# A change to a kernel

A Trainium2 kernel in raw Bass. Each change is traced through the code before it is run; then its result is given, and at the end why.

## The inputs

From the reference program:

~~~python
D_MODEL = 1024
BATCH = 1
SEQ = 1024
DEPTH = 1
BRANCH_WIDTH = D_MODEL // 2
N_BRANCHES = 3
GM_CHUNK = 128
GM_GROUPS = 8
GM_GROUP_DIM = BRANCH_WIDTH // GM_GROUPS
DN_HEADS = 4
DN_HEAD_DIM = BRANCH_WIDTH // DN_HEADS
DN_CHUNK = 64
CONV_WIDTH = 4
SB_HEADS = 8
SB_HEAD_DIM = BRANCH_WIDTH // SB_HEADS
SB_BLOCK = 128
D_FF = 4 * D_MODEL
NORM_EPS = 1e-6
PROJ_SIZES = (BRANCH_WIDTH, BRANCH_WIDTH, BRANCH_WIDTH, BRANCH_WIDTH, BRANCH_WIDTH, BRANCH_WIDTH, DN_HEADS, DN_HEADS, BRANCH_WIDTH, BRANCH_WIDTH, BRANCH_WIDTH, N_BRANCHES * D_MODEL)
P_IN = 9 * BRANCH_WIDTH + 2 * DN_HEADS + N_BRANCHES * D_MODEL
kernel_name = "hybrid_gated_gmlp_deltanet_stickbreaking"
_drawn_inputs = setup_inputs
def setup_inputs(seed: int = 0) -> dict:
    key = jax.random.key(seed)
    ks = jax.random.split(key, 16)
    f32 = jnp.float32
    nrm = lambda k, shp: jax.random.normal(k, shp, f32)
    x = nrm(ks[0], (BATCH, SEQ, D_MODEL))
    norm_g = 1.0 + 0.05 * nrm(ks[1], (DEPTH, 4, D_MODEL))
    w_in = nrm(ks[2], (DEPTH, D_MODEL, P_IN)) * D_MODEL ** -0.5
    b_in = 0.01 * nrm(ks[3], (DEPTH, P_IN))
    sgu_ln_g = 1.0 + 0.05 * nrm(ks[4], (DEPTH, BRANCH_WIDTH))
    sgu_ln_b = 0.01 * nrm(ks[5], (DEPTH, BRANCH_WIDTH))
    w_spatial = nrm(ks[6], (DEPTH, GM_GROUPS, GM_CHUNK, GM_CHUNK)) * GM_CHUNK ** -0.5
    b_spatial = 1.0 + 0.05 * nrm(ks[7], (DEPTH, GM_GROUPS, GM_CHUNK))
    conv_w = nrm(ks[8], (DEPTH, CONV_WIDTH, 3 * BRANCH_WIDTH)) * CONV_WIDTH ** -0.5
    a_log = jnp.log(jax.random.uniform(ks[9], (DEPTH, DN_HEADS), f32, 1.0, 16.0))
    dt = jnp.exp(jax.random.uniform(ks[10], (DEPTH, DN_HEADS), f32, float(np.log(1e-3)), float(np.log(1e-1))))
    dt_bias = dt + jnp.log(-jnp.expm1(-dt))
    dn_norm_g = 1.0 + 0.05 * nrm(ks[11], (DEPTH, DN_HEAD_DIM))
    w_branch = nrm(ks[12], (DEPTH, N_BRANCHES, BRANCH_WIDTH, D_MODEL)) * BRANCH_WIDTH ** -0.5
    w_out = nrm(ks[13], (DEPTH, D_MODEL, D_MODEL)) * D_MODEL ** -0.5
    w_ff1 = nrm(ks[14], (DEPTH, D_MODEL, D_FF)) * D_MODEL ** -0.5
    w_ff2 = nrm(ks[15], (DEPTH, D_FF, D_MODEL)) * D_FF ** -0.5
    return {"x": x, "norm_g": norm_g, "w_in": w_in, "b_in": b_in,
            "sgu_ln_g": sgu_ln_g, "sgu_ln_b": sgu_ln_b, "w_spatial": w_spatial, "b_spatial": b_spatial,
            "conv_w": conv_w, "a_log": a_log, "dt_bias": dt_bias, "dn_norm_g": dn_norm_g,
            "w_branch": w_branch, "w_out": w_out, "w_ff1": w_ff1, "w_ff2": w_ff2}
def setup_inputs(seed=0):
    import zlib
    import numpy as np
    out = dict(_drawn_inputs(seed))
    spreads = {}
    factors = {'b_in': 4.605, 'sgu_ln_g': 4.056, 'sgu_ln_b': 8.0, 'b_spatial': 2.834, 'dn_norm_g': 2.815}
    for name, (base, spread) in spreads.items():
        noise = np.random.default_rng([zlib.crc32(name.encode()), seed]).standard_normal(out[name].shape)
        drawn = base * np.exp(spread * noise) if base else spread * noise
        out[name] = jnp.asarray(drawn.astype(out[name].dtype))
    for name, factor in factors.items():
        out[name] = (out[name] * factor).astype(out[name].dtype)
    return out
~~~

## The kernel

This version passes the check below. Parts that the changes do not touch are left out, as marked.

~~~python
import concourse.bass as bass
from concourse import mybir
from contextlib import ExitStack
import numpy as np
P = 128
D = 1024
S = 1024
KT = D // P
HALF = 512
BW = 512
EPS = 1e-6
NCH = S // P
# ... lines 13 to 21 left out
N_ST = 12
# ... lines 23 to 45 left out
def hybrid_decoder_layer(nc, xT, w_stream, w_bd, w_spT, cols_in, consts_in, outT):
# ... lines 47 to 54 left out
    qT = nc.dram_tensor("hidden_quarters", (7, 16, P, HALF), f32, kind="Internal").ap()
# ... lines 56 to 62 left out
    with top:
# ... lines 64 to 173 left out
        with outer:
# ... lines 175 to 177 left out
            sum_x1 = sb("sum_x1", [P, S])
            c_sq = [sb("c_sq", [P, HALF]), consts[:, C_LEV:C_LEV + 4, :].rearrange("p n c -> p (n c)")]
            f_t = [sb(f"f_t{s}", [P, HALF]) for s in range(2)]
# ... lines 181 to 198 left out
        root_out, root_x1, n_sq = sum_sq, sum_x1, f_t
# ... lines 200 to 227 left out
        gw_load, gu_load = sem("gw_load"), sem("gu_load")
# ... lines 229 to 236 left out
        dn_tt, dn_b = ([sem(f"{n}{g}") for g in range(2)] for n in ("dn_tt", "dn_b"))
# ... lines 238 to 242 left out
        z_ready, b_ready, keep_ready, p_ready, a_raw, a_ready = (
            sem(n) for n in ("z_ready", "b_ready", "keep_ready", "p_ready", "a_raw", "a_ready"))
        turned, at_read, av_done, av_read, masks_set = (
            sem(n) for n in ("turned", "at_read", "av_done", "av_read", "masks_set"))
        y_stored = [sem(f"y_stored{T}") for T in range(2)]
        g_load = [sem(f"g_load{r}") for r in range(2)]
# ... lines 249 to 252 left out
        g_masked = sem("g_masked")
        y1_ld, yc_ld = [sem(f"y1_ld{r}") for r in range(2)], [sem(f"yc_ld{k}") for k in range(4)]
        y1_hr, ya_hr, yc_hr = sem("y1_hr"), sem("ya_hr"), sem("yc_hr")
        y_lr = [sem(n) for n in ("y1_lr", "ya_lr", "yc_lr")]
        gate_ld = [sem(f"gate_ld{s}") for s in range(2)]
        gate_sig = [sem(f"gate_sig{s}") for s in range(2)]
        first_raw, x_first, first_up, first_low = g_load, gw_load, g_masked, g_root
        m_added, mh_ready, ml_ready = sem("m_added"), sem("mh_ready"), sem("ml_ready")
        x_ld = x1_back = x_in
        x1_st = [sem(f"x1_st{h}") for h in range(2)]
        o_sq, o_added, o_total, o_ln, o_root = (sem(n) for n in ("o_sq", "o_added", "o_total", "o_ln", "o_root"))
        c_scaled, x1_ready, c_squared, c_added, c_hi, c_lo = (
            sem(n) for n in ("c_scaled", "x1_ready", "c_squared", "c_added", "c_hi", "c_lo"))
        c_total, c_ln, c_root = sem("c_total"), sem("c_ln"), sem("c_root")
        f_sqr, f_hr, f_lr = sem("f_sqr"), sem("f_hr"), sem("f_lr")
        e_sq, e_added, e_total, e_ln, e_root = (sem(n) for n in ("e_sq", "e_added", "e_total", "e_ln", "e_root"))
        st_mm, st_hi, st_lo, st_sum, st_copy, st_add, st_f = z_ready, b_ready, keep_ready, p_ready, turned, av_done, a_ready
        MM0, HI0, LO0, SUM0, COPY0, ADD0, F0 = 96, 96, 96, 96, 96, 1 + 48, 96
# ... lines 271 to 277 stand in the diff
        old_ld, old_st, OLD0, old_sum, OLDSUM0 = yc_ld[2], yc_ld[3], 16, masks_set, 7
        c_up, c_low, CUP0 = hi_ready[0], lo_ready[0], 64
        ev_a, ev_d = bank_read
        e_scaled, out_ready, out_st = sem("e_scaled"), sem("out_ready"), sem("out_st")
        def tile_of(t, k):
            return t[:, ds(k, 1), :].rearrange("p k s -> p (k s)")
        def settle(eng):
            eng.sem_inc(apart, 1)
        def end_phase(eng, k):
            eng.drain().then_inc(phase, 1)
            eng.wait_ge(phase, 5 * k)
        def leave_phase(pe):
            pe.drain().then_inc(phase, 1)
        def load_weights(sp, n, s, back=0):
            sp.wait_ge(lo_ready[s], n)
            sp.dma_start(w_raw[s][:], w_stream[n - back, s]).then_inc(raw_loaded[s], 16)
        def split_hi(act, n, s, free=False):
            act.wait_ge(raw_loaded[s], 16 * n + 16)
# ... lines 296 to 322 left out
        def product_half(pe, n, s, hf, a_hi, a_lo, fills, ready=None):
# ... lines 324 to 347 left out
        def take_projection(act, n, s, hf, func, shift=0):
# ... lines 349 to 354 left out
        def store_projection(sp, n, s, early=False, shift=0):
# ... lines 356 to 363 left out
        def sp_block(sp, n, s, early=False):
# ... lines 365 to 404 left out
        class Beside:
            def __init__(self, n0, weights, funcs):
                self.n0, self.funcs, self.slot, self.at, self.sum = n0, funcs, 0, 0, 0.0
                self.weights, self.total, self.split = weights, 32 * len(funcs), 0
            def steps(self):
# ... lines 410 to 412 left out
                out = range(self.at, end)
                self.at = end
# ... lines 415 to 432 left out
        def dve_beside(dve, b, lag=0):
            b.steps()
            end = b.at if b.at == b.total else b.at - lag
# ... lines 436 to 488 left out
        for m in range(N_ST):
            SEQ += ([(m + 1, 1)] if m + 1 < N_ST else []) + [(m, 4), (m, 3)]
            SEQ += [(m + 1, p) for p in (2, 6, 5, 7)] if m + 1 < N_ST else []
        MM = {mp: MM0 + i + 1 for i, mp in enumerate(SEQ)}
# ... lines 493 to 495 left out
        EVENTS = {"11": 1, "22": 2, "21": 3, "12": 4}
# ... lines 497 to 499 left out
        def quarter(p, lower):
            a = act_lo if lower else act_hi
            if p in (5, 7, 4):
                return (q_lo if lower else q_hi)[(5, 7, 4).index(p)][:]
# ... lines 504 to 506 left out
        QP = {1: 0, 2: 1, 3: 2, 4: 3, 5: 4, 6: 5, 7: 6}
        PLACES = [[(0, 0), (2, 0), (4, 0), (6, 0), (0, 1), (2, 1), (4, 1)], [(1, 0), (3, 0), (5, 0), (1, 1), (3, 1), (5, 1), (6, 1)]]
        ROLES = {"11": 0, "22": 1, "21": 2, "12": 3, "t1": 4, "t2": 5, "t4": 6, "t3": 3}
        QUARTERS = {"11": 1, "21": 2, "22": 3, "t1": 5, "t3": 7, "t2": 6, "t4": 4}
        SUMS = {"t1": 1, "t3": 2, "t2": 3, "t4": 4}
        def mixed_half(b, hf):
            return mixed[:, b, HALF * hf:HALF * hf + HALF]
        def place(m, role):
            return mixed_half(*PLACES[m % 2][ROLES[role]])
# ... lines 516 to 520 left out
        SUM_OF = {c: SUM0 + 4 * N_ST + 1 + sum(x[0] in (5, 6, 7, 3) for x in CH[:c]) for c in range(N_CH) if CH[c][0] in (5, 6, 7, 3)}
# ... lines 522 to 525 left out
        at, users, counts = 0, [None] * 4, list(WLD0)
        for c, (p, np_, kq) in enumerate(CH):
            wide = 2 if p in (5, 7, 3) else 1
            at += at % 2 if wide == 2 else 0
            HALVES[c] = [(at + j) % 4 for j in range(wide)]
# ... lines 531 to 537 left out
            at += wide
# ... lines 539 to 542 left out
        def weight_slot(c, lower):
            j = c % 4
            return (w_lo if lower else w_hi)[j // 2][:, 4 * (j % 2):4 * (j % 2) + 4, :]
        def temp(c):
            p, np_, kq = CH[c]
            return mixed_half(2 * kq + 1, 0) if p == 5 else c_sq[kq % 2][:, 0:HALF]
        def temp_before(c):
            p, np_, kq = CH[c]
            same = [x for x in range(c) if CH[x][0] in (6, 7, 3) and CH[x][2] % 2 == kq % 2]
            return same[-1] if same else None
        def weight_source(c):
            return temp(c) if c in SUM_OF else raw_half(HALVES[c][0])
        def cell(p, kq, lower):
            if p in (2, 6, 4):
                return ((q_lo if lower else q_hi)[kq] if kq < 3 else (y_lo if lower else y_hi))[:]
            a = act_lo if lower else act_hi
            return a[:, 4 * (kq % 2):4 * (kq % 2) + 4, half_of(kq // 2)]
        def chain_bank(np_):
# ... lines 561 to 568 stand in the diff
        PREP.update({20 + j: [40 + j] for j in range(8)})
        for c in range(29, 37):
            PREP.setdefault(c, []).extend([48 + 2 * (c - 29), 49 + 2 * (c - 29)])
        PREP.update({c: [64 + 2 * (c - 57), 65 + 2 * (c - 57)] for c in range(57, 65)})
        PREP.update({65 + j: [80 + j] for j in range(16)})
# ... lines 574 to 585 stand in the diff
        SQUARES += [(7, 0, 97)] + [(2 * np_, 1, 101 + 4 * np_) for np_ in range(4)]
        FINISH = {100: 0, 101: 1, 103: 2, 104: 3, 106: 4, 107: 5, 109: 6, 110: 7}
        def st_source(m, s):
            g, t = 1 + m // 4, m % 4
            return w_stream[40 + 8 * g + 2 * s + t // 2, t % 2]
        def half_of(hf):
            return slice(HALF * hf, HALF * hf + HALF)
        def half_pass(n0):
            return [(b, n0 + b // 2, b % 2) for b in range(8)]
        def half_product(pe, n, s, hf, a_hi, a_lo, fills, ready=None):
            pe.wait_ge(lo_ready[s], n + 1)
            pe.wait_ge(bank_read[s], 1 + fills)
            t = half_of(hf)
            for k in range(KT):
                if ready is not None:
                    pe.wait_ge(*ready(k))
                nc.tensor.matmul(g_bank[s][:], w_hi[s][:, k, :], a_hi[:, k, t], start=(k == 0), stop=False)
                nc.tensor.matmul(g_bank[s][:], w_hi[s][:, k, :], a_lo[:, k, t], start=False, stop=False)
# ... lines 604 to 615 left out
        def _(sp):
# ... lines 617 to 632 left out
            for one in (*stored, dn_yst, *dn_taken, *y_stored, at_read, av_done, ml_ready, f_lr):
# ... lines 634 to 693 left out
            def load_v(r):
                sp.dma_start(g_v[:, 2 * r:2 * r + 2, :], pT[ROW_V[r]:ROW_V[r] + 2].rearrange("k p s -> p k s")).then_inc(g_load[r], 16)
# ... lines 696 to 703 left out
            for i in range(4):
                for b in range(6):
                    n, s = PAIR_DN + 3 * i + b // 2, b % 2
                    load_weights(sp, n + 1, s, back=-dn_shift(n + 1))
                    if b == 4 and i < 3:
                        for g in range(2):
                            sp.wait_ge(dn_taken[g], 1 + dn_use(i, DN_STAGES.index(f"y{N_LEV - 1}")))
# ... lines 711 to 770 left out
            def load_x1(r):
                hf, q = divmod(r, 4)
                t = half_of(hf)
                sp.dma_start(x_end[:, 2 * q:2 * q + 2, t], x1T[2 * q:2 * q + 2, :, t].rearrange("k p s -> p k s")).then_inc(x1_back[r], 16)
# ... lines 775 to 779 left out
                n = PAIR_OUT + 2 + r
                load_x(r)
                stream(n, n + 1, 0 if n < PAIR_OUT + 4 else 4)
            def store_hidden(e, row, hf):
                sp.wait_ge(f_sqr, e + 1)
                sp.dma_start(fT[row, :, half_of(hf)], f_t[e % 2][:]).then_inc(f_st[e % 2], 16)
            def load_st(m, s):
                sp.wait_ge(lo_ready[s], PAIR_ST + m)
                if m:
                    sp.wait_ge(st_sum, SUM0 + 4 * m)
                sp.dma_start(w_raw[s][:], st_source(m, s)).then_inc(raw_loaded[s], 16)
            for hf in range(2):
                for b, n, s in half_pass(PAIR_FF + 4 * hf):
                    store_hidden(8 * hf + b, b, hf)
                    if n + 2 < PAIR_ST:
                        load_weights(sp, n + 2, s, back=4 if n + 2 < PAIR_FF + 4 else 8)
                    elif n + 2 == PAIR_ST:
# ... lines 797 to 806 stand in the diff
                else:
                    for v in range(2):
                        sp.wait_ge(f_st[v], FST0[v] + 16 * 8)
                    sp.wait_ge(t_lo, TLO0 + 16)
                for h, (row, hf) in enumerate(((t, 0), (t, 1), (4 + t, 0), (4 + t, 1))):
                    sp.dma_start(ring(h)[0], fT[row, :, half_of(hf)]).then_inc(old_ld, 16)
            def store_old(t):
                sp.wait_ge(old_sum, OLDSUM0 + 4 * t + 4)
                for h, p in enumerate((5, 7, 4, 6)):
                    sp.dma_start(qT[QP[p], t], ring(h)[0]).then_inc(old_st, 16)
            def load_quarter(u):
                p, j = PHASES[u // 16], u % 16
                at, h, n = ring(u)
# ... lines 820 to 832 stand in the diff
                p, np_, kq = CH[c]
                if c < 4:
                    sp.wait_ge(lo_ready[1], PAIR_ST + N_ST)
                    sp.wait_ge(st_sum, SUM0 + 4 * N_ST)
                    sp.wait_ge(lo_ready[0], PAIR_ST + N_ST)
                for x in NEEDS[c]:
                    sp.wait_ge(*((st_sum, SUM_OF[x]) if x in SUM_OF else (c_low, CUP0 + x + 1)))
                w = [w_stream[44 + 8 * kq + np_, s] for s in range(2)]
                k1, k2 = slice(0, HALF), slice(HALF, 2 * HALF)
                if p == 5:
                    sp.dma_start(w_raw[HALVES[c][0] // 2][:], w[1]).then_inc(w_ld[HALVES[c][0]], 16)
                    return
                one = w[0][:, k1] if p in (1, 6, 7) else w[0][:, k2] if p in (2, 3) else w[1][:, k2]
                sp.dma_start(raw_half(HALVES[c][0]), one).then_inc(w_ld[HALVES[c][0]], 16)
                if p == 7:
                    sp.dma_start(raw_half(HALVES[c][1]), w[1][:, k1]).then_inc(w_ld[HALVES[c][1]], 16)
                if p == 3:
# ... lines 850 to 854 left out
            for i in range(len(SEQ) + 2):
                now, late = late, []
                m, p = SEQ[i - 1] if 0 < i <= len(SEQ) else (0, 0)
                if p in EVENT_AT and p != 3:
                    late.append((m, EVENT_AT[p]))
                for one in now:
                    store_event(*one)
                if i == 2:
                    for s in range(2):
                        load_st(1, s)
                if p in (4, 3) and m + 2 < N_ST:
                    load_st(m + 2, 0 if p == 4 else 1)
                if p == 4 and 1 <= m < N_ST - 1:
                    for c in ("t1", "t3", "t2"):
                        store_sum(m - 1, c)
                if p == 3 and 1 <= m < N_ST - 1:
                    store_sum(m - 1, "t4")
                if p == 7 and m % 2 == 1 and m <= 7:
# ... lines 873 to 896 stand in the diff
                sp.dma_start(x_end[:, 2 * q:2 * q + 2, t], x1T[2 * q:2 * q + 2, :, t].rearrange("k p s -> p k s")).then_inc(x1_back[r], 16)
            for c in range(-1, N_CH):
                while last_raw + 1 < N_CH and last_raw + 1 <= c + 5 and all(used_at(x) <= c for x in NEEDS[last_raw + 1]):
                    last_raw += 1
                    load_raw(last_raw)
                while last_quarter + 1 < 112 and LO_SLOT.get(ring_before(last_quarter + 1), -1) <= c:
                    last_quarter += 1
                    load_quarter(last_quarter)
                if 9 <= c < 17 and c % 2 == 0:
                    store_sum(N_ST - 1, ("t1", "t3", "t2", "t4")[(c - 10) // 2])
                x = c + 3
# ... lines 908 to 919 stand in the diff
                    sp.dma_start(outT[k, :, half_of(hf)], mixed[:, k, half_of(hf)]).then_inc(out_st, 16)
            sp.wait_ge(out_st, 16 * 2 * KT)
        @block.scalar
        def _(act):
            exp_ln_tables()
            act.wait_ge(g_loaded, 16)
            def root0(hf):
                t = slice(HALF * hf, HALF * hf + HALF)
                act.wait_ge(x_ss, hf + 1)
                nc.scalar.activation(rstd0[:, t], d_bank[hf][:], ACT.Ln, scale=1.0 / D, bias=eps).then_inc(x_ln, 1)
                act.wait_ge(x_ln, hf + 1)
                nc.scalar.activation(rstd0[:, t], rstd0[:, t], ACT.Exp, scale=-0.5).then_inc(x_root, 1)
            for hf in range(2):
                t = slice(HALF * hf, HALF * hf + HALF)
                for k in range(KT):
                    if hf == 0 and k in (0, 2, 3):
                        first_hi(act, max(0, k - 2), 1 if k else 0)
# ... lines 937 to 1155 left out
            def take_x1(hf, k):
# ... lines 1157 to 1163 left out
                act.dma_start(x1T[k, :, t], mixed[:, k, t]).then_inc(x1_st[hf], 16)
# ... lines 1165 to 1180 left out
            def square_hidden(e):
                act.wait_ge(bank_read[e % 2], 1 + FILLS_OUT + PAIR_FF - PAIR_OUT + e // 2 + 1)
                nc.scalar.activation(f_t[e % 2][:], f_t[e % 2][:], ACT.Square).then_inc(f_sqr, 1)
            def square_event(m, c):
                act.wait_ge(st_f, F0 + 4 * m + EVENTS[c])
                nc.scalar.activation(place(m, c), place(m, c), ACT.Square).then_inc(f_sqr, 1)
# ... lines 1187 to 1192 left out
            def later_upper(m, p):
                act.wait_ge(st_sum, SUM0 + 4 * m + {5: 1, 7: 2, 6: 3, 3: 4}[p])
                if m:
                    act.wait_ge(st_mm, MM[m - 1, p])
                elif p == 5:
                    act.wait_ge(blk_done[1], PAIR_ST)
                hi, lo, k = W_OF[p]
                nc.scalar.activation(hi[:, k:k + 4, :], s_t[{5: 0, 7: 1, 6: 2, 3: 0}[p]][:, 0:HALF].rearrange("p (k c) -> p k c", c=P), ACT.Copy).then_inc(st_hi, 1)
            def fourth_upper(m):
                act.wait_ge(raw_loaded[1], 16 * (PAIR_ST + m) + 16)
                act.wait_ge(*((st_mm, MM[m - 1, 4]) if m else (blk_done[1], PAIR_ST)))
                nc.scalar.activation(w_hi[1][:, 4:8, :], w_raw[1][:, HALF:2 * HALF].rearrange("p (k c) -> p k c", c=P), ACT.Copy).then_inc(hi_ready[1], 1)
            def first_upper(m):
                act.wait_ge(raw_loaded[0], 16 * (PAIR_ST + m) + 16)
                act.wait_ge(*((st_mm, MM[m - 1, 2]) if m else (blk_done[0], PAIR_ST)))
                nc.scalar.activation(w_hi[0][:], w_raw[0][:].rearrange("p (k c) -> p k c", k=KT), ACT.Copy).then_inc(hi_ready[0], 1)
            def copy_product(m, p):
                act.wait_ge(st_mm, MM[m, p])
                if m:
                    act.wait_ge(st_add, ADD0 + 3 * (m - 1) + ADDS[{1: "11", 6: "12", 7: "22"}[p]])
                nc.scalar.activation({1: p_first, 6: p_second, 7: p_third}[p], z_bank[m % 2][:], ACT.Copy).then_inc(st_copy, 1)
# ... lines 1214 to 1220 stand in the diff
                    act.wait_ge(st_mm, MM[N_ST - 1, 3])
                else:
                    act.wait_ge(st_mm, MM0 + 84 + LAST_USE[p] + j // 4 + 1)
                nc.scalar.activation(cell(p, j // 4, 0)[:, j % 4, :], at, ACT.Copy).then_inc(f_hr, 1)
            def chunk_upper(c):
                act.wait_ge(st_mm, MM0 + 84 + c - 3 if c >= 4 else MM[N_ST - 1, (1, 2, 5, 4)[c]])
                if c in SUM_OF:
                    act.wait_ge(st_sum, SUM_OF[c])
                else:
                    for h, n in LOADED[c]:
                        act.wait_ge(w_ld[h], n)
                nc.scalar.activation(weight_slot(c, 0), weight_source(c).rearrange("p (k c) -> p k c", c=P), ACT.Copy).then_inc(c_up, 1)
            def square_out(i):
                b, hf, slot = SQUARES[i]
                if i == 0:
                    act.wait_ge(f_lr, 1 + 96)
                if i >= 2:
                    act.wait_ge(e_added, 1 + i - 1)
                if hf and b % 2 == 0:
                    act.wait_ge(ev_d, EV0 + 12 + b // 2 + 1)
                elif hf:
                    act.wait_ge(ev_d, EV0 + 12)
                elif b % 2:
# ... lines 1244 to 1246 left out
                nc.scalar.activation(n_sq[i % 2][:], mixed_half(b, hf), ACT.Square).then_inc(e_sq, 1)
            for hf in range(2):
                for b, n, s in half_pass(PAIR_FF + 4 * hf):
# ... lines 1250 to 1258 left out
                    elif b == 6:
                        first_upper(0)
                    square_hidden(8 * hf + b)
                    if hf:
                        if b == 0:
                            act.wait_ge(c_lo, 2 * KT)
                            for v in range(2):
                                act.wait_ge(x1_st[v], 16 * KT)
# ... lines 1267 to 1274 left out
            for i in range(len(SEQ) + 1):
                now, late = late, []
                m, p = SEQ[i - 1] if i else (0, 0)
                more = m + 1 < N_ST
# ... lines 1279 to 1294 left out
                    first_upper(m + 1)
                if p == 5 and more:
                    later_upper(m + 1, 6)
                    later_upper(m + 1, 5)
                if p == 7 and more:
                    later_upper(m + 1, 7)
                if p == 4 and more:
                    fourth_upper(m + 1)
                if p == 3 and more:
                    later_upper(m + 1, 3)
                if (m, p) == (N_ST - 1, 4):
                    chunk_upper(0)
                    chunk_upper(1)
                for u in FRONT.get((m, p), []):
                    quarter_upper(u)
            for c in range(N_CH):
                if c and CH[c - 1][2] == 3 and CH[c - 1][0] in (1, 5, 4):
# ... lines 1312 to 1322 stand in the diff
                    chunk_upper(c + 2)
                for u in PREP.get(c, []):
                    quarter_upper(u)
                if c == 1:
                    square_event(N_ST - 1, "12")
                for i, (b, hf, slot) in enumerate(SQUARES):
                    if slot == c:
                        square_out(i)
                if c == 99:
                    inverse_norm(act, 0, root_out, e_total, e_ln, e_root)
            square_out(15)
            inverse_norm(act, 1, root_out, e_total, e_ln, e_root)
        @block.tensor
        def _(pe):
            pe.wait_ge(ones_set, 1)
            for n in range(WARM):
                nc.tensor.matmul(c_bank[:, 0:P], ones[:], ones[:], start=True, stop=True)
# ... lines 1340 to 1474 left out
            for i in range(4):
                for x, name in enumerate(DN_STAGES):
                    for g in range(2):
# ... lines 1478 to 1486 left out
                        if name[0] == "x":
                            pe.wait_ge(dn_b[g], (N_LEV - 1) * i + int(name[1:]))
                        for m in range(4):
# ... lines 1490 to 1493 left out
                            elif name == "qk":
                                last = nc.tensor.matmul(o, chunk(d_x[1], n), chunk(d_q, n), start=True, stop=True)
                            elif name == "kT":
                                last = nc.tensor.transpose(o, chunk(d_x[1], n), ident)
                            elif name == "vT":
                                last = nc.tensor.transpose(o, chunk(d_x[2], n), ident)
                            elif name[0] == "t":
                                last = nc.tensor.transpose(o, d_TT[:, n, :], ident)
                            elif name[0] == "x":
                                last = nc.tensor.matmul(o, d_B[:, n, :], d_T[:, n, :], start=True, stop=True)
                            elif name[0] == "y":
# ... lines 1505 to 1597 left out
            for hf in range(2):
                for b, n, s in half_pass(PAIR_FF + 4 * hf):
                    half_product(pe, n, s, hf, act_hi, act_lo, FILLS_OUT + n - PAIR_OUT,
                                 ready=(lambda k: (c_lo, KT * hf + k + 1)) if b == 0 else None)
                    if b == 0:
                        total_of(pe, hf, sum_x1, (c_added, 1 + 8 * hf + 8), c_total)
                        if hf == 0:
                            total_of(pe, 1, sum_sq, (o_added, 1 + 16), o_total)
            def seventh(m, p):
# ... lines 1607 to 1613 left out
                if p == 1 and m >= 2:
                    pe.wait_ge(st_f, F0 + 4 * (m - 2) + EVENTS["21"])
# ... lines 1616 to 1631 left out
                last.then_inc(st_mm, 1)
            for m, p in SEQ:
                seventh(m, p)
            for c, (p, np_, kq) in enumerate(CH):
                pe.wait_ge(c_low, CUP0 + c + 1)
                if np_ == 0:
                    pe.wait_ge(f_lr, 1 + U0[p] + 4 * kq + 4)
                if kq == 0:
                    if p == 1:
                        pe.wait_ge(*((st_f, F0 + 4 * (8 + np_) + EVENTS["21"]) if np_ >= 2 else (bank_read[np_], 1 + FILLS_F2)))
                    elif p == 2:
                        pe.wait_ge(*((ev_d, EV0 + np_ - 1) if np_ >= 2 else (st_add, ADD0 + 3 * N_ST)))
                    elif p == 5:
                        pe.wait_ge(*((ev_a, EV0 + 4 + np_ - 1) if np_ >= 2 else (ev_d, EV0 + 3 + np_)))
                    elif p == 6:
                        pe.wait_ge(ev_a, EV0 + np_ + 1)
                    elif p == 7:
                        pe.wait_ge(ev_d, EV0 + 4 + np_ + 1)
                    elif p == 4:
# ... lines 1651 to 1660 left out
                last.then_inc(st_mm, 1)
# ... lines 1662 to 1668 left out
        def _(dve):
# ... lines 1670 to 1715 left out
            for n in range(1, N_PRE):
                for s in range(2):
                    for hf in range(2):
# ... lines 1719 to 1723 left out
                        elif (s, hf) == (0, 0):
# ... lines 1725 to 1805 left out
            for X in range(-LEAD, 4 * NBK + 2):
                if X >= 2 and (X - 2) % NBK in LAST_OF:
                    i, x = divmod(X - 2, NBK)
                    take_y(i, LAST_OF.index(x))
# ... lines 1810 to 1874 left out
            for i in range(4):
                nxt = i < 3
                for x, name in enumerate(DN_STAGES):
                    for g in range(2):
# ... lines 1879 to 1886 left out
                        elif name == "qk":
                            nc.vector.tensor_tensor(d_qk[:, c, :], p3, d_dt[:, c, :], ALU.mult).then_inc(dn_taken[g], 1)
                        elif name == "kT":
                            nc.vector.tensor_tensor(d_kb[:, c, :], p3, per_row(bd_egc, i, c), ALU.mult)
                            nc.vector.tensor_tensor(d_kt[:, c, :], p3, d_tail[:, c, None].broadcast_to([P, 4, P]), ALU.mult).then_inc(dn_taken[g], 1)
                        elif name == "vT":
# ... lines 1893 to 1933 left out
            dve.wait_ge(g_load[0], 32)
            nc.vector.tensor_tensor(g_sum[:], g_v[:, 0, :], g_v[:, 1, :], ALU.add).then_inc(g_added, 1)
            dve.wait_ge(g_load[1], 32)
# ... lines 1937 to 2023 left out
            nc.vector.memset(sum_x1[:], 0.0).then_inc(c_added, 1)
# ... lines 2025 to 2033 left out
            def split_x1(hf, k):
# ... lines 2035 to 2038 left out
                nc.vector.tensor_tensor(sum_x1[:, t], sum_x1[:, t], c_sq[c % 2][:, 0:HALF], ALU.add).then_inc(c_added, 1)
# ... lines 2040 to 2059 left out
            def ff_root(e, hf):
                if e >= 2:
                    dve.wait_ge(f_st[e % 2], FST0[e % 2] + 16 * (e // 2))
                nc.vector.scalar_tensor_tensor(f_t[e % 2][:], g_bank[e % 2][:], 0.0, root_x1[:, half_of(hf)], ALU.max, ALU.mult).then_inc(bank_read[e % 2], 1)
# ... lines 2064 to 2073 left out
            def sum_lower(kk, p):
                dve.wait_ge(t_hi, THI0 + (12 + kk + 1 if p == 6 else 3 * kk + (5, 7, 4).index(p) + 1))
                k, t = (kk, half_of(0)) if p == 5 else (kk, half_of(1)) if p == 7 else (kk + 4, half_of(0)) if p == 4 else (kk + 4, half_of(1))
                nc.vector.tensor_tensor(quarter(p, 1)[:, kk, :], mixed[:, k, t], quarter(p, 0)[:, kk, :].bitcast(f32), ALU.subtract).then_inc(t_lo, 1)
            def weights_sum(m, p):
# ... lines 2079 to 2085 left out
                elif p == 7:
                    nc.vector.tensor_tensor(s_t[1][:], one[:, 0:HALF], two[:, 0:HALF], ALU.subtract).then_inc(st_sum, 1)
                elif p == 6:
                    dve.wait_ge(st_sum, SUM0 + 4 * m + 1)
                    nc.vector.tensor_tensor(s_t[2][:, 0:HALF], s_t[0][:], one[:, 0:HALF], ALU.subtract).then_inc(st_sum, 1)
                else:
                    dve.wait_ge(st_lo, LO0 + 4 * m + LATER[5])
                    dve.wait_ge(st_sum, SUM0 + 4 * m + 3)
                    nc.vector.tensor_tensor(s_t[0][:], one[:, HALF:2 * HALF], s_t[2][:, 0:HALF], ALU.subtract).then_inc(st_sum, 1)
            def later_lower(m, p):
                dve.wait_ge(st_hi, HI0 + 4 * m + LATER[p])
                dve.wait_ge(st_sum, SUM0 + 4 * m + {5: 1, 7: 2, 6: 3, 3: 4}[p])
                hi, lo, k = W_OF[p]
                nc.vector.tensor_tensor(lo[:, k:k + 4, :], s_t[{5: 0, 7: 1, 6: 2, 3: 0}[p]][:, 0:HALF].rearrange("p (k c) -> p k c", c=P),
                                        hi[:, k:k + 4, :].bitcast(f32), ALU.subtract).then_inc(st_lo, 1)
            def fourth_lower(m):
                dve.wait_ge(hi_ready[1], PAIR_ST + m + 1)
                nc.vector.tensor_tensor(w_lo[1][:, 4:8, :], w_raw[1][:, HALF:2 * HALF].rearrange("p (k c) -> p k c", c=P),
# ... lines 2104 to 2114 stand in the diff
                else:
                    kept, bank_of, done, copied = {"11": (p_first, c_bank, 2, 1), "22": (p_third, o_bank, 5, 7), "12": (p_second, o_bank, 3, 6)}[c]
                    dve.wait_ge(st_mm, MM[m, done])
                    dve.wait_ge(st_copy, COPY0 + 3 * m + COPIES[copied])
                    nc.vector.tensor_tensor(f, kept, bank_of[:], ALU.add).then_inc(st_add, 1)
                    dve.wait_ge(st_add, ADD0 + 3 * m + ADDS[c])
                    whole = f
                nc.vector.scalar_tensor_tensor(f, whole, 0.0, root_x1[:, half_of(int(c[1]) - 1)], ALU.max, ALU.mult).then_inc(st_f, 1)
# ... lines 2123 to 2129 stand in the diff
                nc.vector.tensor_tensor(place(m, c), place(m, one), place(m, two), ALU.subtract).then_inc(h_sum, 1)
            def old_sums(t, half):
                f11, f12, f21, f22 = (ring(h)[0] for h in range(4))
                if half == 0:
                    dve.wait_ge(old_ld, OLD0 + 64 * (t + 1))
                    nc.vector.tensor_tensor(f11, f12, f11, ALU.subtract).then_inc(old_sum, 1)
                    dve.wait_ge(old_sum, OLDSUM0 + 4 * t + 1)
                    nc.vector.tensor_tensor(f12, f22, f12, ALU.subtract).then_inc(old_sum, 1)
                else:
                    dve.wait_ge(old_sum, OLDSUM0 + 4 * t + 2)
                    nc.vector.tensor_tensor(f22, f22, f11, ALU.subtract).then_inc(old_sum, 1)
                    dve.wait_ge(old_sum, OLDSUM0 + 4 * t + 3)
                    nc.vector.tensor_tensor(f21, f21, f22, ALU.subtract).then_inc(old_sum, 1)
            def quarter_lower(u):
                p, j = PHASES[u // 16], u % 16
                dve.wait_ge(f_hr, u + 1)
                at, h, n = ring(u)
                nc.vector.tensor_tensor(cell(p, j // 4, 1)[:, j % 4, :], at, cell(p, j // 4, 0)[:, j % 4, :].bitcast(f32), ALU.subtract).then_inc(f_lr, 1)
            def chunk_lower(c):
                dve.wait_ge(c_up, CUP0 + c + 1)
                if c in SUM_OF:
                    dve.wait_ge(st_sum, SUM_OF[c])
                nc.vector.tensor_tensor(weight_slot(c, 1), weight_source(c).rearrange("p (k c) -> p k c", c=P), weight_slot(c, 0).bitcast(f32),
                                        ALU.subtract).then_inc(c_low, 1)
            def chunk_sum(c):
                p, np_, kq = CH[c]
                for h, n in LOADED[c]:
                    dve.wait_ge(w_ld[h], n)
                one = raw_half(HALVES[c][0])
                if p == 5:
                    if np_:
# ... lines 2161 to 2167 stand in the diff
                past = temp_before(c)
                if past is None:
                    dve.wait_ge(st_lo, LO0 + 4 * N_ST)
                    dve.wait_ge(st_add, ADD0 + 3 * N_ST)
                else:
                    dve.wait_ge(c_low, CUP0 + past + 1)
                    if CH[past][0] == 6:
                        dve.wait_ge(f_st[kq % 2], FST0[kq % 2] + 16 * (8 + 2 * CH[past][1] + CH[past][2] // 2 + 1))
                if p == 6:
                    dve.wait_ge(st_sum, SUM_OF[CI[5, np_, kq]])
                    nc.vector.tensor_tensor(temp(c), temp(CI[5, np_, kq]), one, ALU.subtract).then_inc(st_sum, 1)
                else:
                    nc.vector.tensor_tensor(temp(c), one, raw_half(HALVES[c][1]), ALU.subtract).then_inc(st_sum, 1)
            def take_chunk(c):
                p, np_, kq = CH[c]
                dve.wait_ge(st_mm, MM0 + 84 + c + 1)
                o = chunk_bank(p, np_)[:]
                if p == 2:
                    dve.wait_ge(ev_a, EV0 + np_ + 1)
                    nc.vector.tensor_tensor(mixed_half(2 * np_, 0), mixed_half(2 * np_, 0), o, ALU.add).then_inc(ev_d, 1)
                elif p == 6:
                    dve.wait_ge(ev_a, EV0 + 4 + np_ + 1)
                    nc.vector.tensor_tensor(mixed_half(2 * np_, 1), mixed_half(2 * np_ + 1, 1), o, ALU.add).then_inc(ev_d, 1)
                elif p == 7:
                    dve.wait_ge(ev_d, EV0 + 4 + np_ + 1)
                    nc.vector.tensor_tensor(mixed_half(2 * np_ + 1, 1), mixed_half(2 * np_ + 1, 1), o, ALU.add).then_inc(ev_d, 1)
                else:
                    nc.vector.tensor_tensor(mixed_half(2 * np_, 1), mixed_half(2 * np_, 1), o, ALU.add).then_inc(ev_d, 1)
# ... lines 2196 to 2208 left out
            for hf in range(2):
                for b, n, s in half_pass(PAIR_FF + 4 * hf):
# ... lines 2211 to 2226 left out
                    elif b == 6:
                        split_lo(dve, n + 1, 0)
            for i in range(len(SEQ) + 1):
                m, p = SEQ[i - 1] if i else (0, 0)
                more = m + 1 < N_ST
# ... lines 2232 to 2239 left out
                if p in EVENT_AT:
                    hidden(m, EVENT_AT[p]) if (m, p) != (N_ST - 1, 3) else None
# ... lines 2242 to 2246 left out
                if p == 6 and more:
                    split_lo(dve, PAIR_ST + m + 1, 0)
                    weights_sum(m + 1, 5)
                    weights_sum(m + 1, 7)
                if p == 5 and more:
                    weights_sum(m + 1, 6)
                    later_lower(m + 1, 6)
                    later_lower(m + 1, 5)
                if p == 7 and more:
                    later_lower(m + 1, 7)
                if p == 1 and m:
                    weights_sum(m, 3)
                    if m >= 2:
                        for c in ("t1", "t3", "t2"):
                            hidden_sum(m - 2, c)
                if p == 4 and more:
                    fourth_lower(m + 1)
                    if m:
# ... lines 2265 to 2272 stand in the diff
                    chunk_lower(1)
                for u in FRONT.get((m, p), []):
                    quarter_lower(u)
            for c in range(N_CH):
                if c and CH[c - 1][2] == 3 and CH[c - 1][0] in (2, 6, 7, 3):
# ... lines 2278 to 2283 stand in the diff
                    chunk_sum(c + 3)
                if c + 2 < N_CH:
                    chunk_lower(c + 2)
                for u in PREP.get(c, []):
                    quarter_lower(u)
                if 9 <= c < 17 and c % 2:
                    hidden_sum(N_ST - 1, ("t1", "t3", "t2", "t4")[(c - 9) // 2])
                for i, (b, hf, slot) in enumerate(SQUARES):
                    if slot == c:
                        add_square(i)
                if c in FINISH:
                    if c == 100:
                        dve.wait_ge(e_root, 1)
                    scale_end(0, FINISH[c])
                    add_end(0, FINISH[c])
            take_chunk(N_CH - 1)
            dve.wait_ge(e_root, 2)
            for k in range(KT + 1):
# ... lines 2302 to 2306 left out
        def _(pool):
# ... lines 2308 to 2311 left out
            for i in range(4):
                for lev in range(1, N_LEV):
                    for g in range(2):
                        c = slice(4 * g, 4 * g + 4)
                        if lev == 1:
                            pool.wait_ge(dn_taken[g], 1 + dn_use(i, DN_STAGES.index("gram")))
                        else:
                            pool.wait_ge(dn_prod[g], dn_use(i, DN_STAGES.index(f"x{lev - 1}")))
                        nc.gpsimd.tensor_tensor(d_B[:, c, :], d_at[:, c, :], consts[:, None, C_LEV + lev, :].broadcast_to([P, 4, P]),
                                                ALU.mult).then_inc(dn_b[g], 1)
                    if lev == 1:
                        for g in range(2):
                            c = slice(4 * g, 4 * g + 4)
                            q3 = d_q[:, HALF * g:HALF * g + HALF].rearrange("p (n c) -> p n c", c=P)
                            pool.wait_ge(dn_prod[g], dn_use(i, DN_STAGES.index("qk")))
# ... lines 2327 to 2385 left out
~~~

## The check

Each version is built for the chip and then run in the instruction-level simulator with its race detector on. The run must end, and the outputs must be finite and agree with the reference within bounds. A version can fail by a data race, a semaphore race, a deadlock, NaN or inf, wrong values, a read of memory that it has not written, or a refusal by the build. The simulator fills memory that was never written with NaN and refuses most reads of bytes that still belong to an earlier tile.

## Change 1, to the kernel above

~~~diff
--- before.py
+++ after.py
@@ -271,7 +271,7 @@
         t_scl, t_sum, t_hi, t_lo = dn_scan_mm, dn_scan_ev, g_turned, g_bias
         TSCL0, TSUM0, THI0, TLO0 = 64, 60, 8, 8
         f_st, FST0 = [at_loaded, vT_loaded], (128, 64)
-        q_st, Q0 = dn_b, 24
+        ev_st, EST0, su_st, SST0 = dn_b, 24, g_load, 32
         h_sum, HSUM0 = g_scaled, 4
         r_ld, RLD0 = [dn_loaded, dn_z, dn_rows, gu_load], (192, 64, 128, 32)
         w_ld, WLD0 = [raw_loaded[0], yc_ld[0], raw_loaded[1], yc_ld[1]], (16 * 64, 16, 16 * 64, 16)
@@ -561,8 +561,8 @@
             return (g_bank[0], g_bank[1], z_bank[0], z_bank[1])[np_]
         def chunk_bank(p, np_):
             return chain_bank(np_) if p in (1, 6, 7, 4) else (c_bank, o_bank)[np_ % 2]
-        FRONT = {(N_ST - 1, 2): [0, 1], (N_ST - 1, 6): [2, 3, 4, 5], (N_ST - 1, 7): [6, 7], (N_ST - 1, 4): [8]}
-        PREP = {0: [9], 1: [10, 11, 12], 2: [13, 14, 15]}
+        FRONT = {(N_ST - 2, 3): [0, 1], (N_ST - 1, 2): [2, 3], (N_ST - 1, 6): [4, 5], (N_ST - 1, 5): [6, 7], (N_ST - 1, 7): [8, 9], (N_ST - 1, 4): [10, 11]}
+        PREP = {0: [12, 13], 1: [14, 15]}
         PREP.update({c: [16 + 2 * (c - 4), 17 + 2 * (c - 4)] for c in range(4, 8)})
         PREP.update({c: [24 + c - 8] for c in range(8, 16)})
         PREP.update({16 + j: [32 + 2 * j, 33 + 2 * j] for j in range(4)})
@@ -574,12 +574,17 @@
         PREP.update({81 + j: [96 + j] for j in range(16)})
         LO_SLOT = {u: c for c, us in PREP.items() for u in us}
         def ring(u):
-            h = 2 + u % 2 if u >= 96 else u % 4
-            at = f_t[h][:] if h < 2 else mixed_half(7, h - 2) if u < 16 else sum_x1[:, HALF * (h - 2):HALF * (h - 2) + HALF]
-            n = RLD0[h] + 16 * (u // 4 + 1 if u < 96 else 24 + (u - 96) // 2 + 1)
+            if u in (14, 15):
+                return place(u - 4, "11"), None, None
+            i = u if u < 14 else u - 2
+            h = 2 + u % 2 if u >= 96 else i % 4
+            at = f_t[h][:] if h < 2 else mixed_half(7, h - 2) if u < 18 else sum_x1[:, HALF * (h - 2):HALF * (h - 2) + HALF]
+            n = RLD0[h] + 16 * (i // 4 + 1 if u < 96 else 23 + (u - 96) // 2 + 1)
             return at, h, n
         def ring_before(u):
-            return u - (2 if u >= 96 else 4)
+            if u >= 96:
+                return u - 2 if u >= 98 else u - 4
+            return u - 4 if u < 14 or u >= 20 else u - 6
         SQUARES = []
         for np_ in range(4):
             SQUARES += ([(2 * np_ - 1, 0, 81 + 4 * np_)] if np_ else []) + [(2 * np_, 0, 81 + 4 * np_), (2 * np_ + 1, 1, 82 + 4 * np_)]
@@ -797,10 +802,10 @@
                         load_st(0, s)
             def store_event(m, c):
                 sp.wait_ge(f_sqr, 16 + 4 * m + EVENTS[c])
-                sp.dma_start(qT[QP[QUARTERS[c]], 4 + m], place(m, c)).then_inc(q_st[m % 2], 16)
+                sp.dma_start(qT[QP[QUARTERS[c]], 4 + m], place(m, c)).then_inc(ev_st[m % 2], 16)
             def store_sum(m, c):
                 sp.wait_ge(h_sum, HSUM0 + 4 * m + SUMS[c])
-                sp.dma_start(qT[QP[QUARTERS[c]], 4 + m], place(m, c)).then_inc(q_st[m % 2], 16)
+                sp.dma_start(qT[QP[QUARTERS[c]], 4 + m], place(m, c)).then_inc(su_st[m % 2], 16)
             def load_old(t):
                 if t:
                     sp.wait_ge(old_st, OLD0 + 64 * t)
@@ -820,13 +825,16 @@
                 if u < 4:
                     sp.wait_ge(old_st, OLD0 + 64 * 4)
                 else:
-                    if u in (18, 19):
+                    if u in (20, 21):
                         sp.wait_ge(st_f, F0 + 4 * N_ST)
                     sp.wait_ge(f_lr, 1 + ring_before(u) + 1)
-                if u in (14, 15):
-                    sp.wait_ge(q_st[u % 2], Q0 + 16 * (42 if u == 14 else 38))
-                if u == 47:
-                    sp.wait_ge(q_st[1], Q0 + 16 * 42)
+                if u == 16:
+                    sp.wait_ge(ev_st[0], EST0 + 16 * 18)
+                if u == 31:
+                    sp.wait_ge(ev_st[1], EST0 + 16 * 18)
+                if u == 46:
+                    for v in range(2):
+                        sp.wait_ge(su_st[v], SST0 + 16 * 24)
                 source = qT[QP[p], j] if j >= 4 or p in (5, 6, 7, 4) else fT[j if p == 1 else 4 + j, :, half_of(1 if p == 3 else 0)]
                 sp.dma_start(at, source).then_inc(r_ld[h], 16)
             def load_raw(c):
@@ -873,24 +881,22 @@
                     load_old((m - 1) // 2)
                 if p == 5 and m % 2 == 1 and 3 <= m <= 9:
                     store_old((m - 3) // 2)
+                if (m, p) == (N_ST - 2, 6):
+                    for u in range(4):
+                        load_quarter(u)
                 if (m, p) == (N_ST - 2, 3):
                     for c in range(4):
                         load_raw(c)
-                    for u in range(4):
-                        load_quarter(u)
-                if (m, p) == (N_ST - 1, 6):
-                    load_quarter(4)
-                    load_quarter(5)
-                if (m, p) == (N_ST - 1, 5):
-                    for u in range(6, 10):
-                        load_quarter(u)
+                if m == N_ST - 1 and p in (2, 6, 5, 7):
+                    for u in range(2):
+                        load_quarter(4 + 2 * (2, 6, 5, 7).index(p) + u)
                 if (m, p) == (N_ST - 1, 7):
                     for c in ("t1", "t3", "t2", "t4"):
                         store_sum(m - 1, c)
                 if (m, p) == (N_ST - 1, 4):
-                    for u in (10, 11):
+                    for u in (12, 13):
                         load_quarter(u)
-            last_quarter, last_raw = 11, 3
+            last_quarter, last_raw = 15, 3
             def load_x1(r):
                 hf, q = divmod(r, 4)
                 t = half_of(hf)
@@ -908,12 +914,12 @@
                 if x in SUM_OF and CH[x][0] == 6:
                     sp.wait_ge(st_sum, SUM_OF[x])
                     sp.dma_start(sT[4 * CH[x][1] + CH[x][2]], temp(x)).then_inc(f_st[CH[x][2] % 2], 16)
-                if c == 96:
-                    sp.wait_ge(st_mm, MM0 + 84 + 96)
-                    for hf in range(2):
-                        sp.wait_ge(x1_st[hf], 16 * KT)
-                    for r in range(8):
-                        load_x1(r)
+                if c >= 96 and c % 2 == 0:
+                    if c == 96:
+                        sp.wait_ge(st_mm, MM0 + 84 + 96)
+                        for hf in range(2):
+                            sp.wait_ge(x1_st[hf], 16 * KT)
+                    load_x1((c - 96) // 2)
             for hf in range(2):
                 for k in range(KT):
                     sp.wait_ge(out_ready, KT * hf + k + 1)
@@ -1214,7 +1220,10 @@
             def quarter_upper(u):
                 p, j = PHASES[u // 16], u % 16
                 at, h, n = ring(u)
-                act.wait_ge(r_ld[h], n)
+                if u in (14, 15):
+                    act.wait_ge(f_sqr, 16 + 4 * (u - 4) + EVENTS["11"])
+                else:
+                    act.wait_ge(r_ld[h], n)
                 if p == 1:
                     act.wait_ge(st_mm, MM[N_ST - 1, (1, 2, 6, 3)[j // 4]])
                 elif p == 2:
@@ -1312,11 +1321,14 @@
                     p, np_, kq = CH[c - 1]
                     act.wait_ge(st_mm, MM0 + 84 + c)
                     if p == 1:
-                        act.wait_ge(q_st[0], Q0 + 16 * 42)
+                        act.wait_ge(ev_st[0], EST0 + 16 * 18)
+                        act.wait_ge(su_st[0], SST0 + 16 * 24)
+                        act.wait_ge(f_lr, 1 + 16)
                     b, hf = {1: (2 * np_, 0), 5: (2 * np_ + 1, 1), 4: (2 * np_ + 1, 0)}[p]
                     if p == 5 and np_ == 0:
-                        act.wait_ge(q_st[1], Q0 + 16 * 42)
+                        act.wait_ge(su_st[1], SST0 + 16 * 24)
                     if p == 4 and np_ == 0:
+                        act.wait_ge(ev_st[1], EST0 + 16 * 18)
                         act.wait_ge(c_low, CUP0 + 64)
                     nc.scalar.activation(mixed_half(b, hf), chunk_bank(p, np_)[:], ACT.Copy).then_inc(ev_a, 1)
                 if c + 2 < N_CH:
@@ -2104,11 +2116,14 @@
                                         w_hi[1][:, 4:8, :].bitcast(f32), ALU.subtract).then_inc(lo_ready[1], 1)
             def hidden(m, c):
                 f = place(m, c)
-                dve.wait_ge(q_st[m % 2], Q0 + 16 * 7 * (m // 2))
                 if m < 2:
                     dve.wait_ge(t_lo, TLO0 + 16)
-                elif c == "12":
+                else:
                     dve.wait_ge(h_sum, HSUM0 + 4 * (m - 2) + 4)
+                    if c == "12":
+                        dve.wait_ge(su_st[m % 2], SST0 + 16 * 4 * (m // 2))
+                    else:
+                        dve.wait_ge(ev_st[m % 2], EST0 + 16 * 3 * (m // 2))
                 if c == "21":
                     dve.wait_ge(st_mm, MM[m, 4])
                     whole = z_bank[m % 2][:]
@@ -2123,7 +2138,7 @@
             def hidden_sum(m, c):
                 if c == "t1":
                     dve.wait_ge(f_sqr, 16 + 4 * m + 4)
-                    dve.wait_ge(q_st[m % 2], Q0 + 16 * 7 * (m // 2))
+                    dve.wait_ge(su_st[m % 2], SST0 + 16 * 4 * (m // 2))
                 else:
                     dve.wait_ge(h_sum, HSUM0 + 4 * m + (3 if c == "t4" else 1))
                 one, two = {"t1": ("12", "11"), "t3": ("22", "12"), "t2": ("22", "t1"), "t4": ("21", "t2")}[c]
@@ -2161,7 +2176,8 @@
                         dve.wait_ge(c_low, CUP0 + CI[5, np_ - 1, kq] + 1)
                         dve.wait_ge(st_sum, SUM_OF[CI[6, np_ - 1, kq]])
                     elif kq == 0:
-                        dve.wait_ge(q_st[1], Q0 + 16 * 42)
+                        dve.wait_ge(ev_st[1], EST0 + 16 * 18)
+                        dve.wait_ge(su_st[1], SST0 + 16 * 24)
                         dve.wait_ge(f_lr, 1 + 16)
                     nc.vector.tensor_tensor(temp(c), one, raw_half(HALVES[c][1]), ALU.add).then_inc(st_sum, 1)
                     return
@@ -2265,8 +2281,11 @@
                         hidden_sum(m - 1, "t4")
                 if p == 3 and more:
                     later_lower(m + 1, 3)
+                if (m, p) == (N_ST - 1, 6):
+                    for c in ("t1", "t3"):
+                        hidden_sum(m - 1, c)
                 if (m, p) == (N_ST - 1, 5):
-                    for c in ("t1", "t3", "t2", "t4"):
+                    for c in ("t2", "t4"):
                         hidden_sum(m - 1, c)
                 if (m, p) == (N_ST - 1, 4):
                     chunk_lower(0)
@@ -2278,6 +2297,7 @@
                     take_chunk(c - 1)
                 if c == 0:
                     hidden(N_ST - 1, "12")
+                if c == 22:
                     dve.wait_ge(st_add, ADD0 + 3 * N_ST)
                     nc.vector.memset(sum_sq[:], 0.0).then_inc(e_added, 1)
                 if c + 3 in SUM_OF:
~~~

### Trace

1. Hunks in order.
 - `q_st` becomes `ev_st` (`dn_b`, base 24) and `su_st` (`g_load`, base 32).
 - `FRONT`/`PREP`: quarters 0..11 during the steps, 12..15 at chunks 0 and 1.
 - `ring`: quarters 14, 15 read `place(10,"11")`, `place(11,"11")`; later slots shift by two. `ring_before` follows.
 - Stores: events on `ev_st`, sums on `su_st`.
 - `load_quarter`: new guards at 16, 20/21, 31, 46. Loads are issued earlier; `last_quarter` starts at 15.
 - `load_x1`: one per even chunk from 96.
 - `quarter_upper`: `f_sqr` wait for 14, 15.
 - ACT evacuations: split waits, plus `f_lr`.
 - `hidden`, `hidden_sum`, `chunk_sum`: split waits.
 - Sums of step 10 are split over (11,6) and (11,5). The `sum_sq` memset moves to chunk 22.

2. Store counts. `QUARTERS` names three events and four sums per step, and p = 3 ("12") is never stored. Six steps per parity give 18 events and 24 sums, the old 42. Constants 18 and 24 match.

3. Is base 32 right for `su_st`? `load_v(r)` adds 16 to `g_load[r]`, `first_raw` aliases the same pair, and DVE waits for `g_load[0], 32` and `g_load[1], 32`. That fits 32 as the total. The `first_raw` increments and any clear are left out, so only the visible waits support it. For `dn_b`, Pool increments once per i and level: 4 × (N_LEV−1), the base of 24 already in use.

4. Ring arithmetic. Slot 2 gets u = 2, 6, 10, then u = 16 (i = 14, h = 2, `n` = base + 64, the fourth load). `ring_before(16)` = 10. For u = 17: h = 3, before 11. For u = 18: i = 16, h = 0, fifth load, before 12. For u = 20: i = 18, h = 2, before 16, now in `sum_x1`, guarded by `st_f` ≥ F0+48. At the end u = 92 has i = 90, h = 2, and u = 93 has h = 3. Slot 2 has loads i = 2..90, 23 in all; u = 96 expects 23+0+1 = 24, with `ring_before(96)` = 92. u = 98 goes back to 96. All agree.

5. u = 94, 95 now sit in `f_t[0]`, `f_t[1]`, which the final squares overwrite through `n_sq`. Is that ordered? `square_out(0)` waits `f_lr, 1 + 96`, which covers u = 95, and i = 1 follows on the same engine.

6. Do early loads find stored data? u = 4 loads at (11,2) after `f_lr` ≥ 2. `quarter_lower(0)` runs at DVE (10,3), after hidden step 10 waited for 15 events of even parity (steps 0..8). u = 12 (step 8) is covered. u = 13 needs step 9: it waits for lower 9 at DVE (11,7), after `hidden(11,"11")` at (11,2) waited for 15 odd events. u = 16 waits for 18 even ones, which covers u = 30; u = 31 (step 11) waits for 18 odd ones. Quarter 46 waits for both `su_st` totals. u = 36..45 need sums of steps 0..9, which `hidden(10,"12")` and `hidden(11,"12")` awaited at 20 per parity.

7. Can the early quarters stall? `SEQ` ends (11,1), (10,4), (10,3), (11,2), (11,6), (11,5), (11,7), (11,4), (11,3). Upper 0, 1 at (10,3) wait `MM[11,1]`, issued earlier. Upper 4..7 wait `MM[11,2]`, and 8..11 wait `MM[11,6]`. SP loads 0..3 at (10,6) after `old_st` OLD0+256; the last `store_old(3)` was issued at (9,5). Loads 4/5 need lowers 0/1 (10,3); 6/7 need 2/3 (11,2); 8/9 need 4/5 (11,6); 10/11 need 6/7 (11,5); 12/13 need 8/9 (11,7). Each lower precedes its load step, so no cycle forms. `load_raw` at (10,3) needs `weights_sum(11,3)` from (11,1) and `fourth_lower(11)` from (10,4), both earlier.

8. `hidden_sum(10,"t1")` moves to (11,6) and needs `f_sqr` 16+44, the square of (10,"12"). The ACT call is in left-out lines; its printed `now, late` lag suggests (11,2). ACT at (10,3) and (11,2) otherwise waits for events, weight sums, products and loads already reachable. No blocking is visible.

9. `hidden(m,c)` now waits `h_sum` ≥ 4(m−2)+4 for every event. For m = 11 the sums t1, t3, t2 of step 9 were issued at (11,1) and t4 at (10,4), both before (11,2). Event slots "11", "22", "21" are read by sums and event stores, covered by `h_sum` and `ev_st`. The "12" slot is shared with t3, and `su_st` at 4·(m//2) covers its store. Slots t1, t2, t4 are written only after the `su_st` wait in t1. For m < 2 the removed wait asked only for the base 24.

10. Direct quarters: `place(10,"11")` is half (0,0), `place(11,"11")` is (1,0). Both were squared in place, as stored, and `f_sqr` 57 and 61 prove it. Who overwrites them? ACT evacuation of p = 1, np_ 0 into (0,0) waits `f_lr, 1 + 16`; `chunk_sum` for p = 5, kq 0 into (1,0) waits the same. No step 12 or 13 exists.

11. Quarters 16, 17 now occupy (7,0), (7,1), beyond that `f_lr` 17. The p = 5 temp at kq 3 writes (7,0). Is u = 16 finished? Lower 16 runs at chunk 4 and is itself on DVE. PE waits for phase-two quarters through `f_lr` before `st_mm` of those chunks, and `take_chunk` waits `st_mm`. This orders both readers first. The same chain covers the ACT write of (7,1).

12. Other evacuations: p = 1 writes (0,0), (2,0), (4,0), (6,0), three events and t3 of step 10; it waits both even totals. p = 5 writes (1,1), (3,1), (5,1), all sums, and waits `su_st[1]`. p = 4 writes (1,0), (3,0), (5,0), events, and waits `ev_st[1]`. DVE's p = 6 writes (0..6,1) follow `ev_a` of p = 5, which carries both sum totals. The last sums are stored at SP chunks 10..16, before these waits.

13. The memset of `sum_sq` at chunk 22 keeps its `st_add` wait and precedes the first square slot, 81. `hidden(11,"12")` already waits for the final `st_add`; other printed consumers wait for themselves.

14. `load_x1` r = 0..7 at 96, 98, ..., 110 is eight loads. `FINISH` needs r = 1 at 103 (loaded 98), r = 2 at 106 (100), r = 3 at 109 (102). After 96, SP's waits at those chunks concern earlier DVE work.

15. Weighing: no fault follows from the printed lines. The riskiest new accesses are the direct reads of (0,0) and (1,0), closed by `act.wait_ge(f_lr, 1 + 16)` and the equal DVE wait. The remaining doubt is the partly unseen history of `g_load` and the ACT square lag. The forecast is a pass.

Verdict before the run: it passes the check (chance of passing: 83 in 100).

### Result

The version passed the check.

## Why change 1 passed

A near version failed with a data race:

~~~text
RaceCondition: Single-core race (core 0)
READ(sum_x1) without proper synchronization with prior op WRITE(sum_x1) that updates gu_load to 96, but this READ only waited on gu_load >= 80. The prior op is SDMA packets on HWDGE queue of SP (qSPDynamicHW) engines 0,1,2,3,4,5,6,7,8,9,10,11,12,13,14,15 (#467 on engine 0).
Prior Instruction I-1104 :  SP DMACopy wait:S[f_lr]>=13 out=[dt.float32@sum_x1_set+512:[[1024, 128], [1, 512]]] in=[dt.float32@hidden_set+655360:[[1024, 128], [1, 512]]] queue=qSPDynamicHW mode=Copy oob_is_err=True cce_op=AluOpType.bypass single_packet=False ant_dge_precooked=True  update:S[gu_load]+=16
[cut]
~~~

From that version to this one:

~~~diff
--- before.py
+++ after.py
@@ -579,5 +579,5 @@
             i = u if u < 14 else u - 2
             h = 2 + u % 2 if u >= 96 else i % 4
-            at = f_t[h][:] if h < 2 else mixed_half(7, h - 2) if u < 16 else sum_x1[:, HALF * (h - 2):HALF * (h - 2) + HALF]
+            at = f_t[h][:] if h < 2 else mixed_half(7, h - 2) if u < 18 else sum_x1[:, HALF * (h - 2):HALF * (h - 2) + HALF]
             n = RLD0[h] + 16 * (i // 4 + 1 if u < 96 else 23 + (u - 96) // 2 + 1)
             return at, h, n
~~~

`sum_x1` is also `root_x1`, and `hidden` multiplies by it until the last event. That event, `hidden(N_ST - 1, "12")`, runs on DVE at `c == 0`. The quarter loads therefore may not enter `sum_x1` before it.

In this version `mixed_half(7, h - 2) if u < 18` keeps u = 16 and 17 out. The first loads into `sum_x1` are u = 20 and 21, and `if u in (20, 21): sp.wait_ge(st_f, F0 + 4 * N_ST)` holds them until the last event is done.

The near version said `u < 16`. There u = 17 (i = 15, h = 3) went to the upper half of `sum_x1`, guarded only by `f_lr` ≥ 1 + 11 + 1 = 13, the wait of I-1104. Its count is 32 + 16 × 4 = 96, and offset +512 is half 1. The reader is not named. It is likely the `root_x1` read of event "12", since lower 11 had carried only `gu_load` ≥ 80 to DVE. Nothing ordered that read with the load.

The rule comes from the code and the message: a load into a buffer with two names needs a wait that covers the last compute reader under the other name.

The trace in hindsight. The forecast was right. Step 4 decided it: it places u = 20 in `sum_x1`, "guarded by `st_f` ≥ F0+48", and gives u = 16 and 17 their slots. It never says that `root_x1` is `sum_x1`, so the reason for the guard, and the near failure, went unnamed. Step 15 ranks the direct reads as riskiest instead. Step 11 closes the other side, the reuse of (7,0) and (7,1). One sentence is too broad: step 12 ends by placing the last sums at SP chunks 10..16, "before these waits". That holds only for the odd total, `su_st[1]`. The p = 1 evacuations wait for even totals, whose last sums (step 10) are stored at (11,7), and by the order that `FRONT` and `PREP` imply the first of them comes before chunk 10. The ordering argued there still stands. Steps 3, 8 and 13 rested partly on left-out lines: the other users of `g_load`, the ACT call of `square_event`, and the values of `ADDS`. The pass settles, for the simulator, the `g_load` base of 32 and the square lag. No chip run is shown.

To carry over. When a ring of load slots is renumbered and one slot lies in a buffer with a second name, find the first load that enters it and check that the guard for the last reader under the other name is attached to that load index.
